# More seven-product pairs in the output projection, with two further down-projection weight sums formed in HBM

A Trainium2 kernel in Tile, reviewed for correctness before it was run.

## The reference

~~~python
import jax, jax.numpy as jnp
from jax import lax
import numpy as np
D_MODEL = 2048
BATCH = 1
SEQ = 256
DEPTH = 1
HEAD_DIM = 128
N_FOX = 6
N_SB = 6
N_MEM = 4
N_MEM_TOK = 256
D_FF = 5632
CONV_W = 3
BLOCK_Q = 128
N_BRANCH = 3
EPS = 1e-6
FOX_W = N_FOX * HEAD_DIM
SB_W = N_SB * HEAD_DIM
MEM_W = N_MEM * HEAD_DIM
IN_COLS = 3 * FOX_W + N_FOX + 3 * SB_W + MEM_W + N_BRANCH * D_MODEL
kernel_name = 'fox_stickbreak_memory_gated_hybrid'
def rms_norm(t, g):
    tf = t.astype(jnp.float32)
    y = tf * lax.rsqrt(jnp.mean(tf * tf, axis=-1, keepdims=True) + EPS)
    return (y * g.astype(jnp.float32)).astype(t.dtype)
def split_heads(t, n):
    b, s, _ = t.shape
    return t.reshape(b, s, n, HEAD_DIM).transpose(0, 2, 1, 3)
def merge_heads(t):
    b, h, s, d = t.shape
    return t.transpose(0, 2, 1, 3).reshape(b, s, h * d)
def to_blocks(t):
    b, h, s = t.shape[:3]
    nb = s // BLOCK_Q
    t = t.reshape((b, h, nb, BLOCK_Q) + t.shape[3:])
    return jnp.moveaxis(t, 2, 0)
def from_blocks(t):
    nb, b, h, q, d = t.shape
    return jnp.moveaxis(t, 0, 2).reshape(b, h, nb * q, d)
def forgetting_attention(q, k, v, log_f):
    s_len = q.shape[2]
    scale = HEAD_DIM ** -0.5
    c = jnp.cumsum(log_f, axis=-1)
    key_pos = jnp.arange(s_len)
    def block(args):
        q_blk, c_blk, i = args
        q_pos = i * BLOCK_Q + jnp.arange(BLOCK_Q)
        s = jnp.einsum('bhqd,bhkd->bhqk', q_blk, k).astype(jnp.float32) * scale
        s = s + c_blk[..., :, None] - c[..., None, :]
        s = jnp.where(key_pos[None, :] <= q_pos[:, None], s, -jnp.inf)
        p = jax.nn.softmax(s, axis=-1)
        return jnp.einsum('bhqk,bhkd->bhqd', p.astype(v.dtype), v)
    nb = s_len // BLOCK_Q
    out = lax.map(block, (to_blocks(q), to_blocks(c), jnp.arange(nb)))
    return from_blocks(out)
def stick_breaking_attention(q, k, v):
    s_len = q.shape[2]
    scale = HEAD_DIM ** -0.5
    key_pos = jnp.arange(s_len)
    def block(args):
        q_blk, i = args
        q_pos = i * BLOCK_Q + jnp.arange(BLOCK_Q)
        z = jnp.einsum('bhqd,bhkd->bhqk', q_blk, k).astype(jnp.float32) * scale
        before = key_pos[None, :] < q_pos[:, None]
        log_beta = jax.nn.log_sigmoid(z)
        log_1m = jnp.where(before, log_beta - z, 0.0)
        log_remain = lax.cumsum(log_1m, axis=log_1m.ndim - 1, reverse=True) - log_1m
        a = jnp.where(before, jnp.exp(log_beta + log_remain), 0.0)
        return jnp.einsum('bhqk,bhkd->bhqd', a.astype(v.dtype), v)
    nb = s_len // BLOCK_Q
    out = lax.map(block, (to_blocks(q), jnp.arange(nb)))
    return from_blocks(out)
def memory_attention(q, k, v):
    s = jnp.einsum('bhqd,bhmd->bhqm', q, k).astype(jnp.float32) * (HEAD_DIM ** -0.5)
    p = jax.nn.softmax(s, axis=-1)
    return jnp.einsum('bhqm,bhmd->bhqd', p.astype(v.dtype), v)
def causal_depthwise_conv(u, w, b):
    c = u.shape[-1]
    y = lax.conv_general_dilated(u, w[:, None, :], window_strides=(1,),
                                 padding=[(CONV_W - 1, 0)],
                                 dimension_numbers=('NWC', 'WIO', 'NWC'),
                                 feature_group_count=c)
    return y + b
def setup_inputs(seed: int = 0) -> dict:
    key = jax.random.key(seed)
    ks = jax.random.split(key, 24)
    f32 = jnp.float32
    nrm = lambda k, shape, fan_in: jax.random.normal(k, shape, f32) * (fan_in ** -0.5)
    gain = lambda k, shape: 1.0 + 0.05 * jax.random.normal(k, shape, f32)
    x = jax.random.normal(ks[0], (BATCH, SEQ, D_MODEL), f32)
    mem = jax.random.normal(ks[1], (BATCH, N_MEM_TOK, D_MODEL), f32)
    b_forget = (jnp.linspace(1.0, 6.0, N_FOX, dtype=f32)[None, :]
                + 0.1 * jax.random.normal(ks[4], (DEPTH, N_FOX), f32))
    return {
        'x': x,
        'mem': mem,
        'g_mix': gain(ks[2], (DEPTH, D_MODEL)),
        'w_in': nrm(ks[3], (DEPTH, D_MODEL, IN_COLS), D_MODEL),
        'b_forget': b_forget,
        'g_q_fox': gain(ks[5], (DEPTH, HEAD_DIM)),
        'g_k_fox': gain(ks[6], (DEPTH, HEAD_DIM)),
        'g_mem': gain(ks[7], (DEPTH, D_MODEL)),
        'w_mem_kv': nrm(ks[8], (DEPTH, D_MODEL, 2 * MEM_W), D_MODEL),
        'g_q_mem': gain(ks[9], (DEPTH, HEAD_DIM)),
        'g_k_mem': gain(ks[10], (DEPTH, HEAD_DIM)),
        'w_br_fox': nrm(ks[11], (DEPTH, FOX_W, D_MODEL), FOX_W),
        'w_br_sb': nrm(ks[12], (DEPTH, SB_W, D_MODEL), SB_W),
        'w_br_mem': nrm(ks[13], (DEPTH, MEM_W, D_MODEL), MEM_W),
        'b_gate': 0.01 * jax.random.normal(ks[14], (DEPTH, N_BRANCH, D_MODEL), f32),
        'w_out': nrm(ks[15], (DEPTH, D_MODEL, D_MODEL), D_MODEL),
        'g_ffn': gain(ks[16], (DEPTH, D_MODEL)),
        'w_up': nrm(ks[17], (DEPTH, D_MODEL, 2 * D_FF), D_MODEL),
        'conv_w': nrm(ks[18], (DEPTH, CONV_W, 2 * D_FF), CONV_W),
        'conv_b': 0.01 * jax.random.normal(ks[19], (DEPTH, 2 * D_FF), f32),
        'w_down': nrm(ks[20], (DEPTH, D_FF, D_MODEL), D_FF),
    }
def reference(x, mem, g_mix, w_in, b_forget, g_q_fox, g_k_fox, g_mem, w_mem_kv,
              g_q_mem, g_k_mem, w_br_fox, w_br_sb, w_br_mem, b_gate, w_out,
              g_ffn, w_up, conv_w, conv_b, w_down):
    b, s, _ = x.shape
    cuts = np.cumsum([FOX_W, FOX_W, FOX_W, N_FOX, SB_W, SB_W, SB_W, MEM_W]).tolist()
    for l in range(DEPTH):
        h = rms_norm(x, g_mix[l])
        proj = h @ w_in[l]
        fq, fk, fv, f_logit, sq, sk, sv, mq, gates = jnp.split(proj, cuts, axis=-1)
        qa = rms_norm(split_heads(fq, N_FOX), g_q_fox[l])
        ka = rms_norm(split_heads(fk, N_FOX), g_k_fox[l])
        va = split_heads(fv, N_FOX)
        log_f = jax.nn.log_sigmoid(f_logit.astype(jnp.float32) + b_forget[l].astype(jnp.float32))
        o_fox = merge_heads(forgetting_attention(qa, ka, va, log_f.transpose(0, 2, 1)))
        o_sb = merge_heads(stick_breaking_attention(split_heads(sq, N_SB), split_heads(sk, N_SB),
                                                    split_heads(sv, N_SB)))
        mkv = rms_norm(mem, g_mem[l]) @ w_mem_kv[l]
        mk, mv = jnp.split(mkv, 2, axis=-1)
        qm = rms_norm(split_heads(mq, N_MEM), g_q_mem[l])
        km = rms_norm(split_heads(mk, N_MEM), g_k_mem[l])
        o_mem = merge_heads(memory_attention(qm, km, split_heads(mv, N_MEM)))
        g = jax.nn.sigmoid(gates.reshape(b, s, N_BRANCH, D_MODEL) + b_gate[l])
        merged = (g[:, :, 0] * (o_fox @ w_br_fox[l])
                  + g[:, :, 1] * (o_sb @ w_br_sb[l])
                  + g[:, :, 2] * (o_mem @ w_br_mem[l]))
        x = x + merged @ w_out[l]
        h2 = rms_norm(x, g_ffn[l])
        u = causal_depthwise_conv(h2 @ w_up[l], conv_w[l], conv_b[l])
        u_gate, u_val = jnp.split(u, 2, axis=-1)
        x = x + (jax.nn.silu(u_gate) * u_val) @ w_down[l]
    return x
_drawn_inputs = setup_inputs
def setup_inputs(seed=0):
    import zlib
    import numpy as np
    out = dict(_drawn_inputs(seed))
    spreads = {}
    factors = {'g_q_fox': 6.513,
     'g_k_fox': 7.273,
     'g_mem': 8.0,
     'g_q_mem': 8.0,
     'g_k_mem': 8.0,
     'b_gate': 8.0,
     'conv_b': 29.339,
     'g_ffn': 5.923}
    for name, (base, spread) in spreads.items():
        noise = np.random.default_rng([zlib.crc32(name.encode()), seed]).standard_normal(out[name].shape)
        drawn = base * np.exp(spread * noise) if base else spread * noise
        out[name] = __import__('jax').numpy.asarray(drawn.astype(out[name].dtype))
    for name, factor in factors.items():
        out[name] = (out[name] * factor).astype(out[name].dtype)
    return out
~~~

## The kernel before

This version passed the check below.

Parts that the change does not touch are left out, as marked.

~~~python
from collections import deque
from contextlib import ExitStack
from itertools import cycle
import concourse.bass as bass
import concourse.tile as tile
from concourse import mybir
from concourse.masks import make_identity
from concourse._compat import with_exitstack
F32 = mybir.dt.float32
F32R = mybir.dt.float32r
AF = mybir.ActivationFunctionType
ALU = mybir.AluOpType
AX = mybir.AxisListType
P = 128
S = 256
NT = S // P
D = 2048
KT = D // P
HD = 128
N_FOX, N_SB, N_MEM = 6, 6, 4
FOX_W, SB_W, MEM_W = N_FOX * HD, N_SB * HD, N_MEM * HD
D_FF = 5632
FT = D_FF // P
EPS = 1e-6
SCALE = HD ** -0.5
NEG = -3.0e38
C_LOGIT = 3 * FOX_W
C_SB = C_LOGIT + N_FOX
C_MQ = C_SB + 3 * SB_W
C_GATE = C_MQ + MEM_W
PIECE = 1024
WBUFS = 4
SBUFS = 4
BLOCKS = 14
GS = 3
PF = (6, 5)
DU = 22
# ... lines 38 to 63 left out
):
    nc = tc.nc
    nc.scalar.preload_act_table_set("natural_log_exp_and_others")
    cst = ctx.enter_context(tc.tile_pool(name="cst", bufs=1))
    wp = ctx.enter_context(tc.tile_pool(name="wp", bufs=WBUFS))
    xt_pool = ctx.enter_context(tc.tile_pool(name="xt_pool", bufs=1))
    sm = ctx.enter_context(tc.tile_pool(name="sm", bufs=4))
    idle = cst.tile([P, 448], mybir.dt.bfloat16, name="idle")
    nc.vector.memset(idle, 0.0)
    sm_pad = sm.tile([P, 160], F32, tag="pad", bufs=1, name="sm_pad")
    nc.gpsimd.memset(sm_pad, 0.0)
    pp = ctx.enter_context(tc.tile_pool(name="pp", bufs=8, space=bass.MemoryType.PSUM))
    def bank(name):
        return pp.tile([P, 512], F32, tag="bank", name=name)
# ... lines 78 to 84 left out
    def later(gen):
        waiting.append(gen)
    background = []
    def tick(beside=True):
        if beside:
            for g in background:
                next(g, None)
        while waiting and len(active) < window[0]:
            active.append([waiting.popleft(), 0])
        for a in list(active):
            if a[1] > 0:
# ... lines 96 to 112 left out
    def piece(src, a, n, name):
        raw = wp.tile([P, PIECE], F32, tag="raw", name=f"raw_{name}")
        hi = wp.tile([P, PIECE], F32R, tag="hi", bufs=SBUFS, name=f"hi_{name}")
        lo = wp.tile([P, PIECE], F32R, tag="lo", bufs=SBUFS, name=f"lo_{name}")
        m = a * n
        pin(nc.sync.dma_start(raw[:, :m].rearrange("p (a n) -> p a n", a=a), src))
        pin(nc.scalar.copy(hi[:, :m], raw[:, :m]))
        pin(nc.vector.tensor_tensor(lo[:, :m], raw[:, :m], hi[:, :m].bitcast(F32), ALU.subtract))
        return (
            hi[:, :m].rearrange("p (a n) -> p a n", a=a),
            lo[:, :m].rearrange("p (a n) -> p a n", a=a),
        )
    def passes(o, xk, t, wh, wl, first, last):
        xh = xk[:, t * P : (t + 1) * P]
        xl = xk[:, S + t * P : S + (t + 1) * P]
        pin(nc.tensor.matmul(o, lhsT=xh, rhs=wh, start=first, stop=False))
        pin(nc.tensor.matmul(o, lhsT=xl, rhs=wh, start=False, stop=False))
        pin(nc.tensor.matmul(o, lhsT=xh, rhs=wl, start=False, stop=last))
    def product(x_of, w, nk, n0, n, name):
        ps = [bank(f"{name}_{t}") for t in range(NT)]
        wv = w.rearrange("(k p) n -> p k n", p=P)
        for k in range(0, nk, 2):
            a = min(2, nk - k)
            wh, wl = piece(wv[:, k : k + a, n0 : n0 + n], a, n, f"{name}_{k}")
            order = [(j, t) for j in range(a) for t in range(NT)]
            if k + a == nk:
                order.sort(key=lambda jt: jt[1])
            for j, t in order:
                xk = x_of(k + j)
                xs_ = xk[:, t * P : (t + 1) * P], xk[:, S + t * P : S + (t + 1) * P]
                three(ps[t][:, :n], *xs_, (wh[:, j], wl[:, j]), k + j == 0, k + j == nk - 1)
            tick()
        return ps
    def split_to(dst, src):
        nc.scalar.copy(dst[..., :S], src)
        nc.vector.tensor_tensor(dst[..., S:], src, dst[..., :S].bitcast(F32), ALU.subtract)
    def split_scaled(dsts, srcs, gs):
        for dst, src, g in zip(dsts, srcs, gs):
            pin(nc.scalar.activation(dst[:, :S], src, AF.Copy, scale=g))
        for dst, src, g in zip(dsts, srcs, gs):
            pin(
                nc.vector.scalar_tensor_tensor(
                    dst[:, S:], src, g, dst[:, :S].bitcast(F32), ALU.mult, ALU.subtract
                )
            )
    def transposed(dst, src, g, k, name, n=2):
        ps = bank(f"{name}_{k}")
        for j in range(n):
            for t in range(NT):
                pin(
                    nc.tensor.transpose(
                        ps[:, j * S + t * P : j * S + (t + 1) * P], src[:, t, (k + j) * P : (k + j + 1) * P], ident
                    )
                )
        js = range(n)
        split_scaled([dst(k + j) for j in js], [ps[:, j * S : (j + 1) * S] for j in js], [g(k + j) for j in js])
    def k_tiles(name):
        most = xt_pool.tile([P, KT - 2, 2 * S], F32R, tag="xt", name=name)
        rest = []
        def at(k):
            if k < KT - 2:
                return most[:, k]
            if not rest:
                rest.append(xt_pool.tile([P, 2, 2 * S], F32R, tag="xu", name=f"{name}_rest"))
            return rest[0][:, k - KT + 2]
        at.pair = lambda p: most[:, 2 * p : 2 * p + 2]
        return at
    o_plans = ("eessssse", "eessssse")
    g_plans = (("", "esesesee", "esesesee"), ("esesesee", "esesesee", "esesesee"))
    d_plans = (
        "efefefef" + "sef" * 4 + "ssefsfssfssee",
        "efsss" * 3 + "efssfsssssee",
    )
    in_hbm = [("d", 1, pr) for pr in range(14, 16)]
    T1, T3, T4, T2 = range(4)
    FS2, FS4, FS3, FS1 = range(4)
    in_order = tc.keep_in_program_order
    dram = ctx.enter_context(tc.tile_pool(name="dram", bufs=1, space=bass.MemoryType.DRAM))
    by_k = lambda w: w[0].rearrange("(k p) n -> p k n", p=P)
    o_sevens = (0, 1, 2, 3, 6)
    pairs = lambda name, n: o_sevens if name == "o" else range(n)
    sums_of = {}
    ordered = [False]
    halves = deque(
        (name, by_k(w), nb, pr, h)
        for name, w, plans in (("o", w_out, o_plans), ("d", w_down, d_plans))
        for nb, plan in enumerate(plans)
        for pr in pairs(name, plan.count("s"))
        if (name, nb, pr) not in in_hbm
        for h in range(2)
    )
    def sums_in(w):
        both = w[:, 1:2].to_broadcast([P, 2, w.shape[2]])
        in_order(nc.vector.tensor_tensor(w[:, 0:2], w[:, 0:4:3], both, ALU.add))
        in_order(nc.vector.tensor_tensor(w[:, T2], w[:, T1], w[:, T2], ALU.add))
        in_order(nc.vector.tensor_tensor(w[:, T4], w[:, T2], w[:, T4], ALU.add))
    def kept_for(name, nb, pr):
        if (name, nb, pr) not in sums_of:
            at = f"kept_{name}{nb}_{pr}"
            sums_of[name, nb, pr] = dram.tile([P, 4, 512], F32, tag=at, name=at)
        return sums_of[name, nb, pr]
    def half_sums(staging, period, add, store, end):
        while halves and end not in issued:
            name, wv, nb, pr, h = halves.popleft()
            kept = kept_for(name, nb, pr)
            w = staging(f"pre_{name}{nb}_{pr}_{h}").rearrange("p (i c) -> p i c", i=4)
            n0 = nb * PIECE + h * 256
            for n in range(2):
                in_order(
                    nc.sync.dma_start(
                        w.rearrange("p (k n) c -> p k n c", k=2)[:, :, n],
                        wv[:, 2 * pr : 2 * pr + 2, n0 + n * 512 : n0 + n * 512 + 256],
                    )
                )
            for _ in range(add):
                yield
            sums_in(w)
            for _ in range(store - add):
                yield
            in_order(nc.sync.dma_start(kept[:, :, h * 256 : (h + 1) * 256], w))
            for _ in range(period - store):
                yield
    def pair_sums_ahead(staging, period, add, store, most=99, delay=0):
        due = deque()
        clock = 0
        for _ in range(delay):
            yield
        def step():
            while due and due[0][0] <= clock:
                _, kept, w = due.popleft()
                in_order(nc.sync.dma_start(kept, w))
        periods = cycle(period if isinstance(period, tuple) else (period,))
        while len(halves) > 1 and halves[0][-1] == 0 and most:
            most -= 1
            name, wv, nb, pr, _ = halves.popleft()
            halves.popleft()
            kept = kept_for(name, nb, pr)
            w = staging(f"pre_{name}{nb}_{pr}")
            in_order(
                nc.sync.dma_start(
                    w.rearrange("p (k c) -> p k c", k=2), wv[:, 2 * pr : 2 * pr + 2, nb * PIECE : (nb + 1) * PIECE]
                )
            )
            w = w.rearrange("p (i c) -> p i c", i=4)
            due.append((clock + store, kept, w))
            for t in range(next(periods)):
                if t == add:
# ... lines 260 to 267 left out
    def sums_in_hbm(period):
        mark = cst.tile([P, 1], F32, tag="rows", name="mark")
        for name, nb, pr in in_hbm:
            while not a_done:
                yield
# ... lines 273 to 281 left out
    def first_sums():
# ... lines 283 to 286 left out
        for h in range(2):
            w = block(f"pre_{name}{nb}_{pr}_{h}").rearrange("p (i c) -> p i c", i=4)
            two.append(w)
            n0 = nb * PIECE + h * 256
            for n in range(2):
# ... lines 292 to 302 left out
        for _ in range(3):
            yield
        for h, w in enumerate(two):
            in_order(nc.sync.dma_start(kept[:, :, h * 256 : (h + 1) * 256], w))
            yield
    def parts(src, name):
        n = src.shape[1]
        hi = wp.tile([P, PIECE], F32R, tag="hi", bufs=SBUFS, name=f"hi_{name}")
        lo = wp.tile([P, PIECE], F32R, tag="lo", bufs=SBUFS, name=f"lo_{name}")
# ... lines 312 to 314 left out
    def three(o, ah, al, w, first=False, last=False):
# ... lines 316 to 318 left out
        fix(nc.tensor.matmul(o, lhsT=ah, rhs=w[1], start=False, stop=last))
    def pair_sums(pair, w, groups):
        v = pair.bitcast(F32).rearrange("p k (l c) -> p k l c", l=2)
        wa, wr = w if isinstance(w, tuple) else (w[:, :512], w[:, 512:])
# ... lines 323 to 349 left out
    def blocked(name, w, nb, n0, plan, pair, sums, raw_tile, t4_tile, gathered, ready=None, form=None, apart=None):
        wv = by_k(w)
        X = [[bank(f"x{name}{nb}_{t}_{n}") for n in range(2)] for t in range(NT)]
        Y = []
# ... lines 354 to 365 left out
        def eight(p, first, last):
            by_bank = last and apart is not None
            w = []
            for j in range(2):
                w.append(parts(load(2 * p + j), f"{name}{nb}_{2 * p + j}"))
                if not by_bank:
                    for t in range(NT):
# ... lines 373 to 375 left out
            if by_bank:
                for t in range(NT):
                    for n in range(2):
# ... lines 379 to 382 left out
                        if m < 512:
                            apart.append(bank("apart")[:, m:])
                            for j in range(2):
                                wj = [part[:, m:] for part in w[j][n]]
# ... lines 387 to 438 left out
        ep = [p for p in range(len(plan) - plan.count("f")) if p not in sp]
        for i, c in enumerate(plan):
            if c == "s":
                if s == 0:
# ... lines 443 to 458 left out
    ident = cst.tile([P, P], F32, name="ident")
    make_identity(nc, ident)
    xres = cst.tile([P, NT, D], F32, tag="xres", name="xres")
    xv = x[0].rearrange("(t p) d -> p t d", p=P)
    mv = mem[0].rearrange("(t p) d -> p t d", p=P)
    memres = xt_pool.tile([P, NT, D], F32, tag="xt", name="memres")
    all_rows = cst.tile([2 * KT + 4, 2, P], F32, tag="rows", name="all_rows")
# ... lines 466 to 482 left out
    bfor = cst.tile([P, N_FOX], F32, name="bfor")
    ones_r = cst.tile([P, P], F32R, name="ones_r")
    ones = ones_r.bitcast(F32)
    nc.gpsimd.memset(ones, 1.0)
    upto = cst.tile([P, P], F32, name="upto")
# ... lines 488 to 490 left out
    after_r = cst.tile([P, P], F32R, name="after_r")
# ... lines 492 to 494 left out
    qscale = cst.tile([P, 1], F32, name="qscale")
    nc.vector.memset(qscale, SCALE)
    keep_busy(7)
    gmem_c = cst.tile([P, KT], F32, name="gmem_c")
    to_columns(rows_mem, gmem_c, "mem")
    gmix_c = cst.tile([P, 2 * KT + 4], F32, name="gmix_c")
# ... lines 501 to 503 left out
    gh = cst.tile([P, 4], F32, name="gh")
    taps = cst.tile([P, 4, 2 * FT], F32, tag="taps", name="taps")
    def constants():
        rows = all_rows[:, 1]
        nc.sync.dma_start(rows[:KT], tiles_of(g_mix[0]))
        yield
        for c, g in enumerate((g_q_fox, g_k_fox, g_q_mem, g_k_mem)):
            nc.sync.dma_start(rows[2 * KT + c : 2 * KT + c + 1], g)
            if c % 2:
# ... lines 513 to 515 left out
        to_columns(rows, gmix_c, "mix")
        for c, s in enumerate((SCALE, 1.0, SCALE, 1.0)):
            pin(nc.vector.tensor_scalar_mul(gh[:, c : c + 1], gmix_c[:, 2 * KT + c : 2 * KT + c + 1], s))
        yield
        nc.sync.dma_start(bfor, b_forget[0].partition_broadcast(P))
        taps_rows = block("taps_rows")[: 2 * FT, : 4 * P].rearrange("c (j p) -> c j p", p=P)
        nc.sync.dma_start(taps_rows[:, :3], conv_w[0].rearrange("j (c p) -> c j p", p=P))
        yield
# ... lines 524 to 528 left out
    def rsqrt_mean(dst, ss, n, count, name):
        a = sm.tile([P, 16], F32, tag="nwa", name=f"nwa_{name}")
        t = sm.tile([P, 16], F32, tag="nwt", name=f"nwt_{name}")
        y = sm.tile([P, 16], F32, tag="nwy", name=f"nwy_{name}")
# ... lines 533 to 539 left out
    def junk(name):
        return sm.tile([P, 512], F32, tag="junk", bufs=2, name=name)
# ... lines 542 to 549 left out
    def row_rstd(dst, ss, name):
        tot = sm.tile([P, NT], F32, tag="tot", name=f"tot_{name}")
        nc.vector.tensor_reduce(tot, ss, AX.X, ALU.add)
        rsqrt_mean(dst, tot, NT, D, name)
    scales = cst.tile([P, 4, NT], F32, name="scales")
    rstd, rneg, rstd_m, rstd_f = (scales[:, i] for i in range(4))
    ssm = cst.tile([P, NT, 4], F32, name="ssm")
    ssx = cst.tile([P, NT, 4], F32, name="ssx")
    ssf = cst.tile([P, NT, 4], F32, name="ssf")
    mix = ctx.enter_context(ExitStack())
    op = mix.enter_context(tc.tile_pool(name="op", bufs=1))
    bp = mix.enter_context(tc.tile_pool(name="bp", bufs=BLOCKS))
    gp = mix.enter_context(tc.tile_pool(name="gp", bufs=3))
    def block(name, dt=F32):
        return bp.tile([P, 1024], dt, tag="blk", name=name)
# ... lines 565 to 568 left out
    def plain_heads(ps, rs, name):
        y = rows_of(block(f"y_{name}"))
        for t in range(NT):
            nc.scalar.activation(y[:, t], ps[t], AF.Copy, scale=rs[:, t : t + 1])
        return y
    def norm_heads(ps, rs, name):
        y = plain_heads(ps, rs, name)
        ss = sm.tile([P, NT * 4], F32, tag="hss", name=f"hss_{name}")
# ... lines 577 to 582 left out
        r = sm.tile([P, NT * 4], F32, tag="hr", name=f"hr_{name}")
# ... lines 584 to 608 left out
    memT = op.tile([P, KT, 2 * S], F32R, tag="ot", name="memT")
# ... lines 610 to 619 left out
    def kv_part(k, c, wh, wl):
        for t in range(NT):
            passes(kv[c][t], memT[:, k], t, wh, wl, k == 0, k == KT - 1)
    to_mT = lambda k, n=2: transposed(lambda j: memT[:, j], memres, gmem, k, "mT", n)
    w = {}
    def kv_half(k, c, tiles):
# ... lines 626 to 637 left out
    def kv_tiles(k):
        return [
            wp.tile([P, PIECE], dt, tag=tag, bufs=n, name=f"{tag}_kv{k}")
# ... lines 641 to 689 left out
    finish()
    kmT = heads_of(block("kmT"))
    y = norm_heads(kv[0], rstd_m, "mk")
    vm = rows_of(block("vm"))
    for t in range(NT):
        nc.scalar.activation(vm[:, t], kv[1][t], AF.Copy, scale=rstd_m[:, t : t + 1])
# ... lines 696 to 698 left out
    oT = op.tile([P, N_FOX + N_SB + N_MEM, 2 * S], F32R, tag="ot", name="oT")
    def softmax_rows(dst, src, name):
        nm = sm.tile([P, 1], F32, tag="nm", name=f"nm_{name}")
        nc.vector.tensor_reduce(nm, src, AX.X, ALU.max, negate=True)
        rs = sm.tile([P, 1], F32, tag="rs", name=f"rs_{name}")
# ... lines 704 to 706 left out
    def weighted(pT, v, h, oh, o):
        c = slice((h % 4) * HD, (h % 4 + 1) * HD)
        vh = v[h // 4]
        nc.tensor.matmul(o[:, :S], lhsT=vh[:, 0, c], rhs=pT[:, :S], start=True, stop=False)
        nc.tensor.matmul(o[:, P:S], lhsT=vh[:, 1, c], rhs=pT[:, S : S + P], start=False, stop=True)
        split_to(oT[:, oh, :], o[:, :S])
    background.append(first_sums())
    ps = proj(C_MQ, MEM_W, "mq")
    finish()
    staged = cst.tile([P, 2, 2 * PIECE], F32, tag="xres", name="staged")
    turn = [0]
    def in_turn(name):
        turn[0] += 1
        return staged[:, turn[0] % 2]
    background.append(pair_sums_ahead(in_turn, PF, 3, 7, most=14))
    qm = heads_of(block("qm"))
    y = norm_heads(ps, rstd, "mq")
    later(heads_T(y, qm, (gh[:, 2:3], gh[:, 2:3]), 2, "mq"))
    def mem_head(h):
        yield from until("mk", "mq")
        b = block(f"sm_{h}")
        s = b[:, : NT * S].rearrange("p (i s) -> p i s", i=NT)
        pT = b[:, NT * S :].rearrange("p (j s) -> p j s", j=NT)
# ... lines 730 to 750 left out
    for c in range(3):
        ps = proj(c * 512, 512, f"f{c}")
        qk[c] = heads_of(block(f"qk_fox{c}"))
        y = norm_heads(ps, rstd, f"f{c}")
        gs = [gh[:, 0:1] if 4 * c + 2 * pr < N_FOX else gh[:, 1:2] for pr in range(2)]
# ... lines 756 to 759 left out
    ps = proj(2048, 262, "f4")
    vf[1] = rows_of(block("vf1"))
    logits = cst.tile([P, 4, NT * N_FOX], F32, name="logits").rearrange("p i (t h) -> p i t h", t=NT)
    fl, lf, ab, cq = (logits[:, i] for i in range(4))
# ... lines 764 to 773 left out
    def running_sums():
# ... lines 775 to 781 left out
        for h0, n, tag, bufs in ((0, 4, "pre", 1), (4, 2, "bg", 3)):
            row = dram.tile([S, n], F32, tag=f"ck_row{n}", name=f"ck_row{n}")
            nc.gpsimd.dma_start(row.rearrange("(t p) h -> p t h", t=NT), cq[:, :, h0 : h0 + n])
            every = gp.tile([P, S * n], F32, tag=tag, bufs=bufs, name=f"ck{n}")
# ... lines 786 to 791 left out
    ps = proj(1536, 512, "f3")
    vf[0] = rows_of(block("vf0"))
    for t in range(NT):
        nc.scalar.activation(vf[0][:, t], ps[t], AF.Copy, scale=rstd[:, t : t + 1])
    issued.add("vf0")
    def fox_head(h):
        yield from until("sums", "f0", "f1", "f2")
        q, k = qk[h // 4][:, h % 4], qk[(N_FOX + h) // 4][:, (N_FOX + h) % 4]
        b = block(f"fx_{h}")
        s = (b[:, 2 * S : 2 * S + P], b[:, 2 * S + P : 3 * S + P])
        pT = b[:, : 3 * P]
        A = bank(f"fa_{h}")
        B = bank(f"fb_{h}")
        nc.tensor.matmul(B[:, :P], lhsT=q[:, :P], rhs=k[:, :P], start=True, stop=True)
        nc.tensor.matmul(A[:, S:], lhsT=q[:, P:], rhs=k, start=True, stop=True)
        for i, sp in enumerate((B[:, :P], A[:, S:])):
            nk = (i + 1) * P
            nc.vector.scalar_tensor_tensor(s[i], sp, cq[:, i, h : h + 1], ck[h][:, :nk], ALU.add, ALU.subtract)
# ... lines 810 to 827 left out
    for c in range(3):
        ps = proj(C_SB + c * 512, 512, f"s{c}")
        qs[c] = heads_of(block(f"qk_sb{c}"))
        y = plain_heads(ps, rstd, f"s{c}")
        gs = [qscale if 4 * c + 2 * pr < N_SB else None for pr in range(2)]
# ... lines 833 to 840 left out
    def sb_head(h):
        yield from until("s0", "s1", "s2")
        q, k = qs[h // 4][:, h % 4], qs[(N_SB + h) // 4][:, (N_SB + h) % 4]
        b = block(f"sb_{h}")
        lb, l1 = b[:, :W3], b[:, W3 : 2 * W3]
        Z = bank(f"z_{h}")
# ... lines 847 to 855 left out
        yield 2
        parts_of = block(f"ls_{h}", F32R).rearrange("p (i c) -> p i c", i=2)
        ls = [parts_of[:, i, :W3] for i in range(2)]
        nc.scalar.copy(ls[0], l1)
# ... lines 860 to 863 left out
            nc.tensor.matmul(r[:, :W3], lhsT=after_r, rhs=ls[i], start=i == 0, stop=False)
        for i in range(2):
            nc.tensor.matmul(r[:, P:S], lhsT=ones_r, rhs=ls[i][:, S:], start=False, stop=i == 1)
        nc.vector.tensor_tensor(lb, lb, r[:, :W3], ALU.add)
        nc.scalar.activation(lb, lb, AF.Exp)
        diagonal(lb)
        yield 2
        yield from until("vs0", "vs1")
        weighted(lb, vs, h, N_FOX + h, Z)
    window[0] = 3
    for h in range(N_SB):
        later(sb_head(h))
    ps = proj(C_SB + 1536, 512, "s3")
    vs[0] = rows_of(block("vs0"))
    for t in range(NT):
        nc.scalar.activation(vs[0][:, t], ps[t], AF.Copy, scale=rstd[:, t : t + 1])
    issued.add("vs0")
    ps = proj(C_SB + 2048, 256, "s4")
    vs[1] = rows_of(block("vs1"))
    for t in range(NT):
        nc.scalar.activation(vs[1][:, t, :256], ps[t][:, :256], AF.Copy, scale=rstd[:, t : t + 1])
    issued.add("vs1")
    for g in background:
        deque(g, 0)
    background.clear()
    xs = cst.tile([P, GS, 4, 2, P], F32R, tag="xres", name="xs")
    def x_sums():
        for _ in range(4):
            yield
        for p in range(GS):
            pair_sums(xT.pair(p), (junk(f"xa_{p}"), junk(f"xr_{p}")), [(xs[:, p], slice(0, 4))])
            for _ in range(3):
                yield
    background.append(x_sums())
    background.append(
        half_sums(lambda name: gp.tile([P, 1024], F32, tag="pre", bufs=1, name=name), 8, 2, 5, "merged")
    )
    mT = [None] * (KT // 2)
    branches = ((w_br_fox, 0, N_FOX, 0), (w_br_mem, N_FOX + N_SB, N_MEM, 2), (w_br_sb, N_FOX, N_SB, 1))
    def merged_T(acc, n):
        yield 1
        for pr in range(2):
            m = block(f"mT_{n}_{pr}", F32R).rearrange("p (j s) -> p j s", j=2)
            tp = bank(f"mt_{n}_{pr}")
            for j in range(2):
                for t in range(NT):
                    c = (2 * pr + j) * P
                    nc.tensor.transpose(tp[:, j * S + t * P : j * S + (t + 1) * P], acc[:, t, c : c + P], ident)
            split_to(m, tp.rearrange("p (j s) -> p j s", j=2))
            mT[2 * n + pr] = m
            yield
    ms = {}
    def merged_sums():
        yield 1
        for p in range(4):
            ms[p] = block(f"ms_{p}", F32R).rearrange("p (f l q) -> p f l q", f=4, l=2)
            pair_sums(mT[p], block(f"mw_{p}"), [(ms[p], slice(0, 4))])
            yield 3
    def last_merged_sums():
        yield 2
        after = op.tile([P, KT, 2 * S], F32R, tag="ot", name="m_after")
        ms[6] = after[:, 0:2].rearrange("p k c -> p (k c)").rearrange("p (f l q) -> p f l q", f=4, l=2)
        pair_sums(mT[6], block("mw_6"), [(ms[6], slice(0, 4))])
    raw_g = lambda name: wp.tile([P, PIECE], F32, tag="raw", name=name)
    def sigmoids(tiles):
        for v in tiles:
            in_order(nc.scalar.activation(v, v, AF.Sigmoid))
            yield
    ordered[0] = True
    for m in range(2):
        gate = []
        for b, plan in enumerate(g_plans[m]):
            g, bias = [], []
            def biases(m=m, b=b, bias=bias):
                for n in (2 * m, 2 * m + 1):
                    bias.append(gp.tile([P, 512], F32, tag="bg", name=f"bg_{n}_{b}"))
                    nc.sync.dma_start(bias[-1], b_gate[0, b, n * 512 : (n + 1) * 512].partition_broadcast(P))
            def gathered(n0, Y, m=m, b=b, g=g, bias=bias):
                w = block(f"gw_{m}_{b}")
                g += [rows_of(block(f"g_{m}_{b}_{n}")) for n in range(2)]
                e, f = w[:, :512], w[:, 512:]
                scaled = lambda dst, src, c, n: nc.vector.scalar_tensor_tensor(
                    dst, src, c, bias[n], ALU.mult, ALU.add
                )
                nc.scalar.copy(e, Y[0])
                scaled(g[0][:, 0], Y[0], rstd[:, 0:1], 0)
                nc.vector.tensor_tensor(e, e, Y[1], ALU.add)
                yield
                nc.vector.tensor_tensor(f, e, Y[2], ALU.add)
                scaled(g[1][:, 0], f, rneg[:, 0:1], 1)
                nc.vector.tensor_tensor(f, e, Y[3], ALU.add)
                scaled(g[0][:, 1], f, rstd[:, 1:2], 0)
                yield
                nc.vector.tensor_tensor(f, f, Y[2], ALU.add)
                scaled(g[1][:, 1], f, rneg[:, 1:2], 1)
            def ready():
                finish()
                if "heads" not in issued:
                    issued.add("heads")
                    window[0] = 2
                    later(sigmoids(gate[0] + gate[1]))
                biases()
            def scaled_sums(n, ps, add):
                for t in range(NT):
                    nc.vector.scalar_tensor_tensor(g[n][:, t], ps[t], rstd[:, t : t + 1], add[t], ALU.mult, ALU.add)
            c0 = C_GATE + b * D + m * PIECE
            gate.append(g)
            if not plan:
                biases()
                for n in range(2):
                    ps = proj(c0 + n * 512, 512, f"g{n}_{b}")
                    g.append(rows_of(block(f"g_{m}_{b}_{n}")))
                    scaled_sums(n, ps, [bias[n]] * NT)
                continue
            X = blocked(
                "g", w_in, f"{m}{b}", c0, plan, lambda p, j: xT(2 * p + j), lambda p, f: xs[:, p, f], raw_g, block,
                gathered, ready,
            )
            for n in range(2):
                scaled_sums(n, [X[t][n] for t in range(NT)], [g[n][:, t] for t in range(NT)])
                nc.scalar.activation(g[n], g[n], AF.Sigmoid)
        if m == 1:
            later(merged_sums())
        for n in range(2):
            acc = gate[branches[0][3]][n]
            for i, (w, k0, nk, b) in enumerate(branches):
                ps = product(lambda k: oT[:, k0 + k], w[0], nk, (2 * m + n) * 512, 512, f"b{2 * m + n}_{b}")
                if (m, n, i) == (1, 0, 1):
                    xres = cst.tile([P, NT, D], F32, tag="xres", name="xres_again")
                    for t in range(NT):
                        nc.sync.dma_start(xres[:, t], xv[:, t])
                for t in range(NT):
                    g = gate[b][n]
                    if i == 0:
                        nc.vector.tensor_tensor(acc[:, t], g[:, t], ps[t], ALU.mult)
                    else:
                        nc.vector.tensor_tensor(g[:, t], g[:, t], ps[t], ALU.mult)
                        nc.vector.tensor_tensor(acc[:, t], acc[:, t], g[:, t], ALU.add)
            later(merged_T(acc, 2 * m + n))
    ordered[0] = False
    hT = k_tiles("hT")
    rbc = cst.tile([P, S], F32, tag="rbc", name="rbc")
    def hidden_T(n):
        yield 1 if n == 3 else 0
        transposed(hT, xres, gffn, 4 * n, "hT")
        transposed(hT, xres, gffn, 4 * n + 2, "hT")
        square_part(ssf, xres, n, "f")
        yield
        if n == 3:
            row_rstd(rstd_f, ssf, "f")
            row = dram.tile([NT, P], F32, tag="rstd_row", name="rstd_row")
            nc.gpsimd.dma_start(row.rearrange("t p -> p t"), rstd_f)
            nc.gpsimd.dma_start(rbc, row.rearrange("t p -> (t p)").partition_broadcast(P))
    issued.add("merged")
    loads = [0]
    def raw_tile(name, own):
        loads[0] += 1
        at = loads[0] % (WBUFS + 2) if loads[0] > 10 else 0
        if at < WBUFS:
            return wp.tile([P, PIECE], F32, tag="raw", name=name)
        if at == WBUFS:
            return own(name)
        return xt_pool.tile([P, PIECE], F32, tag="xu", name=name)
    raw_o = lambda name: raw_tile(name, lambda name: gp.tile([P, PIECE], F32, tag="pre", bufs=1, name=name))
    t4_o = (junk, lambda name: block(name)[:, :512])
    later(last_merged_sums())
    for nb, plan in enumerate(o_plans):
        X = blocked(
            "o", w_out, nb, nb * PIECE, plan, lambda p, j: mT[p][:, j], lambda p, f: ms[p][:, f], raw_o, t4_o[nb],
            lambda n0, Y: gather(n0, Y, block),
        )
        for n in range(2):
            for t in range(NT):
                o = xres[:, t, nb * PIECE + n * 512 : nb * PIECE + (n + 1) * 512]
                nc.vector.tensor_tensor(o, o, X[t][n], ALU.add)
            later(hidden_T(2 * nb + n))
    assert all(next(g, None) is None for g in background)
    background.clear()
    mix.close()
    ff = ctx.enter_context(tc.tile_pool(name="ff", bufs=1))
    FA = FT - 4
    aT = ff.tile([P, FA, 2 * S], F32R, bufs=1, name="aT")
    ends = []
    ends_tile = lambda name, dt: ff.tile([P, 2, PIECE], dt, tag="ends", bufs=1, name=name)
    background.append(
        pair_sums_ahead(lambda name: ends_tile(name, F32).rearrange("p i c -> p (i c)"), 8, 1, 5, delay=DU)
    )
    a_done = []
    background.append(sums_in_hbm(40))
    def a_pair(p):
        if p < FA // 2:
            return aT[:, 2 * p : 2 * p + 2]
        if not ends:
            ends.append(ends_tile("a_ends", F32R).rearrange("p i (k c) -> p i k c", k=2))
        return ends[0][:, p - FA // 2]
    uv = ctx.enter_context(ExitStack())
    cp = uv.enter_context(tc.tile_pool(name="cp", bufs=2))
    upv = w_up[0].rearrange("(k p) n -> p k n", p=P)
    pads = []
    def padded():
        for i in range(2):
            u = cp.tile([P, S + 2], F32, bufs=1, name=f"u_{i}")
            nc.vector.memset(u[:, 0:2], 0.0)
            pads.append(u)
    ys = {}
    def out_of(ps, dst):
        nc.scalar.copy(dst, ps[:, S:])
        nc.vector.tensor_tensor(dst, dst, ps[:, :S], ALU.add)
        return dst
    def y_tile(f, s):
        return cp.tile([P, S], F32, tag="y", bufs=6, name=f"y_{f}_{s}")
    def taken(cr, y, f, s):
        ct = s * FT + f
        u = pads[f % 2]
        ins = nc.vector.tensor_tensor(u[:, 2:], cr, rbc, ALU.mult)
        if y is not None:
            in_order(ins)
        y = y_tile(f, s) if y is None else y
        tap = lambda j: taps[:, j, ct : ct + 1]
        nc.scalar.activation(y, u[:, 2:], AF.Identity, scale=tap(2), bias=tap(3))
        nc.vector.scalar_tensor_tensor(y, u[:, 1 : S + 1], tap(1), y, ALU.mult, ALU.add)
        nc.vector.scalar_tensor_tensor(y, u[:, 0:S], tap(0), y, ALU.mult, ALU.add)
        if s == 0:
            nc.scalar.activation(y, y, AF.Silu)
            ys[f] = y
        else:
            g = ys.pop(f)
            nc.vector.tensor_tensor(g, g, y, ALU.mult)
            a_done.append(a_pair(f // 2)[:, f % 2])
            split_to(a_done[-1], g)
    def conv(ps, f, s):
        taken(out_of(ps, cp.tile([P, S], F32, tag="cr", bufs=2, name=f"cr_{f}_{s}")), None, f, s)
        return
        yield
    def first_convs(ps):
        kept = []
        padded()
        for f in range(4):
            kept.append(out_of(ps[f], y_tile(f, 0)))
            if f % 2:
                yield
        yield 3
        for f in range(4):
            taken(kept[f], kept[f], f, 0)
            yield
    def second_convs(ps):
        yield
        for f in range(4):
            deque(conv(ps[f], f, 1), 0)
            yield 1
    for f0 in range(0, FT, 4):
        if f0 == FA:
            assert not halves
            for g in background:
                deque(g, 0)
            background.clear()
        for s in range(2):
            ps = [bank(f"u{f0 + i}_{s}") for i in range(4)]
            c0 = s * D_FF + f0 * P
            for k in range(0, KT, 2):
                hi, lo = piece(upv[:, k : k + 2, c0 : c0 + 512], 2, 512, f"u{f0}_{s}_{k}")
                for j in range(2):
                    first, last = k + j == 0, k + j == KT - 1
                    for i in range(4):
                        c = slice(i * P, (i + 1) * P)
                        nc.tensor.matmul(ps[i], lhsT=hi[:, j, c], rhs=hT(k + j), start=first, stop=False)
                        nc.tensor.matmul(
# ... lines 1131 to 1139 left out
    def place(shape, dt, tag, name):
        if not dn:
            uv.close()
            dn.append(ctx.enter_context(tc.tile_pool(name="dn", bufs=1)))
        return dn[0].tile(shape, dt, tag=tag, name=name)
    ov = out[0].rearrange("(t p) d -> p t d", p=P)
    N0, N1 = (plan.count("s") for plan in d_plans)
    sf = xt_pool.tile([P, 28, 2, P], F32R, tag="xt", name="sf")
# ... lines 1148 to 1163 left out
    def form():
        p = formed[0]
        formed[0] += 1
        if p == 9:
            sf_rest.extend(cst.tile([P, 2, P], F32R, tag=tag, name=f"sf_{tag}") for tag in ("rbc", "taps", "rows"))
        if p < 9:
            groups = [(sf[:, 3 * p : 3 * p + 3], slice(0, 3))]
        elif p == 9:
            sf_more.append(place([P, 2, 2, P], F32R, "sf", "sf_more"))
            groups = [(sf_more[0], slice(0, 2)), (sf_rest[2], 2)]
        else:
            groups = [(s_of(p, f), f) for f in range(3)]
        pair_sums(a_pair(p), tmp_d(f"fw_{p}"), groups + [(s_of(p, FS1), FS1)])
    loads[0] = 0
    raw_d = lambda name: raw_tile(name, lambda name: place([P, PIECE], F32, "raw", name))
    for nb, plan in enumerate(d_plans):
        apart = [] if nb == 1 else None
        X = blocked(
# ... lines 1182 to 1196 left out
_INS = [
# ... lines 1198 to 1200 left out
_OUTS = [((1, 256, 2048), 'float32')]
def kernel(**inputs):
# ... lines 1203 to 1209 left out
    for name in _INS:
        a = _np.ascontiguousarray(inputs[name])
        arrays[f"in_{name}_dram"] = a
        args.append(nc.dram_tensor(f"in_{name}_dram", a.shape, _mybir.dt.from_np(a.dtype), kind="ExternalInput").ap())
    for i, (shape, dtype) in enumerate(_OUTS):
        dt = _mybir.dt.from_np(_np.dtype(dtype))
        args.append(nc.dram_tensor(f"out_{i}_dram", shape, dt, kind="ExternalOutput").ap())
# ... lines 1217 to 1222 left out
~~~

## The change

The output projection handles its eight K-pairs with either eight block products ("e") or a seven-product scheme on precomputed sums ("s"). The change turns pair 5 into a seven-product pair in both column halves, so TensorE does less work there. The activation sums for pairs 5 and 6 go into the region that `oT` frees. To keep the number of weight sums staged through SBUF constant, two more down-projection pairs have their sums formed directly in HBM, at a shorter spacing.

~~~diff
--- before.py
+++ after.py
@@ -176,21 +176,21 @@
                 rest.append(xt_pool.tile([P, 2, 2 * S], F32R, tag="xu", name=f"{name}_rest"))
             return rest[0][:, k - KT + 2]
         at.pair = lambda p: most[:, 2 * p : 2 * p + 2]
         return at
-    o_plans = ("eessssse", "eessssse")
+    o_plans = ("esssssse", "esssssse")
     g_plans = (("", "esesesee", "esesesee"), ("esesesee", "esesesee", "esesesee"))
     d_plans = (
         "efefefef" + "sef" * 4 + "ssefsfssfssee",
         "efsss" * 3 + "efssfsssssee",
     )
-    in_hbm = [("d", 1, pr) for pr in range(14, 16)]
+    in_hbm = [("d", 1, pr) for pr in range(12, 16)]
     T1, T3, T4, T2 = range(4)
     FS2, FS4, FS3, FS1 = range(4)
     in_order = tc.keep_in_program_order
     dram = ctx.enter_context(tc.tile_pool(name="dram", bufs=1, space=bass.MemoryType.DRAM))
     by_k = lambda w: w[0].rearrange("(k p) n -> p k n", p=P)
-    o_sevens = (0, 1, 2, 3, 6)
+    o_sevens = (0, 1, 2, 3, 5, 6)
     pairs = lambda name, n: o_sevens if name == "o" else range(n)
     sums_of = {}
     ordered = [False]
     halves = deque(
@@ -921,10 +921,13 @@
             yield 3
     def last_merged_sums():
         yield 2
         after = op.tile([P, KT, 2 * S], F32R, tag="ot", name="m_after")
-        ms[6] = after[:, 0:2].rearrange("p k c -> p (k c)").rearrange("p (f l q) -> p f l q", f=4, l=2)
-        pair_sums(mT[6], block("mw_6"), [(ms[6], slice(0, 4))])
+        for i, p in enumerate((5, 6)):
+            ms[p] = after[:, 2 * i : 2 * i + 2].rearrange("p k c -> p (k c)")
+            ms[p] = ms[p].rearrange("p (f l q) -> p f l q", f=4, l=2)
+            pair_sums(mT[p], block(f"mw_{p}"), [(ms[p], slice(0, 4))])
+            yield 1
     raw_g = lambda name: wp.tile([P, PIECE], F32, tag="raw", name=name)
     def sigmoids(tiles):
         for v in tiles:
             in_order(nc.scalar.activation(v, v, AF.Sigmoid))
@@ -1048,9 +1051,9 @@
     background.append(
         pair_sums_ahead(lambda name: ends_tile(name, F32).rearrange("p i c -> p (i c)"), 8, 1, 5, delay=DU)
     )
     a_done = []
-    background.append(sums_in_hbm(40))
+    background.append(sums_in_hbm(24))
     def a_pair(p):
         if p < FA // 2:
             return aT[:, 2 * p : 2 * p + 2]
         if not ends:
~~~

## The check

The check is the build for the chip, then a run in the instruction-level simulator with its race detector on. The run must end, and the outputs must be finite and agree with the reference within bounds. The ways it can end:

A. it passes
B. a data race: two accesses to the same memory (SBUF, PSUM or DRAM) that nothing orders, a PSUM bank conflict among them
C. a semaphore race: a wait that different increments can meet, or an increment or clear that is not ordered with a wait and can change what the wait sees
D. deadlock or hang: instructions wait on each other for ever, whether the build finds the cycle, the simulator stops, or the run times out
E. NaN or inf turns up in an output or on the way
F. wrong values: finite, but they differ from the reference by more than the check allows
G. a read of memory that was never written or still holds another tile's data, or an access out of bounds
H. the build refuses the kernel: no space, an operand or instruction that the hardware rules do not allow, or a check of the builder such as low-precision accumulation
I. the chip stops the program with an error

## The review, before the run

**Staging counts.**
- The output projection had 5 × 2 = 10 staged pairs and now has 12.
- `d_plans` hold 11 and 16 "s", which is 27. Minus `in_hbm` that was 25 staged pairs and is now 23.
- The total is 35 pairs, or 70 halves, both before and after. The parity that `halves[0][-1] == 0` needs and `assert not halves` are unaffected.
- If `first_sums` takes one pair, as it appears to, it and `most=14` cover 15 pairs. All 12 output pairs are therefore stored before use.

**Indices.**
- `o_sevens` has six entries, matching six "s" in each plan. The "e" pairs become 4 and 7, which covers all eight.
- `in_hbm` pairs 12..15 lie inside the 16 of `d_plans[1]`.

**Layout of `after`.** Each slice is [P, 2, 512], 1024 columns, and equals f4 × l2 × q128. Pairs 5 and 6 use disjoint rows of the tile. The tile waits for the last readers of `oT`, which are the branch products.

**HBM sums.** Four items at period 24 take about 96 ticks. Roughly 160 ticks precede `f0 == FA`, where the background is drained anyway. Each pair has its own DRAM tile. `mark` is rewritten twice more under tracked dependencies.

**Numerics.** One more pair uses the same split and the same scheme as its neighbours. This is low risk.

**Existence of `ms[5]` and `ms[6]`.** `window[0]` is 2, and `merged_sums` still sits in its last `yield 3` when the output projection starts. `last_merged_sums` thus starts around tick 4, and forms `ms[5]` around tick 7 and `ms[6]` around tick 9. With two ticks per "e" and at least two per "s", the uses come after 10 and 12 ticks. With one tick per "s" the lookup would fail, but that count is unlikely.

**PSUM banks: the least trusted place.**
- `pp` has 8 banks. `blocked` holds four in `X` from the first "e" and four more in `Y` from the first "s" until the gather. Nothing is then left for anyone else.
- `later(merged_T(acc, 2 * m + n))` for n = 3 is queued just before this phase. It begins with `yield 1`, so its two `tp = bank(...)` transposes come at ticks 3 and 4.
- An "e" loads two pieces and most likely ticks once per piece. The old "ee" gave exactly four ticks, so both transposes had their banks before `Y` was first written.
- The new plan has one "e", hence two ticks. The transposes now fall inside or after the first seven-product pair, where `X` and `Y` can hold all eight banks.
- The gate phase starts with one "e" too, but its `ready()` calls `finish()` before `Y` is taken. The "o" call passes no `ready`.
- The down projection shows the same care. `d_plans[0]` has four "e" before its first "s".

**Cycle if the banks are full.**
- `mt_3_0` waits for a bank. Banks come back only after the gather of `Y`, and the gather needs the "s" on pair 6.
- That product needs `ms[6]`, which is built from `mT[6]`, which is the output of `mt_3_0`.
- If only `mt_3_1` is stuck, the `blk` tag still closes the loop. `mT_3_1` must be first written before `mw_5` and `mw_6`, and those feed `ms[5]` and `ms[6]`.

This would be found at build as a slot deadlock. What could save it is a default `finish()` at `s == 0` in the unseen lines. Ticks inside the seven-product routine early enough that fewer than four `Y` banks are written would also save it.

**Blocks.** Eight `mT` and four `ms` leave two of 14 slots. `mw_5`, `mw_6` and the gather use them in turn.

A 0.38, B 0.03, C 0.01, D 0.47, E 0.01, F 0.03, G 0.01, H 0.05, I 0.01

Forecast: D

## The result

The version deadlocked.

~~~text
DeadlockException: Deadlock detected!
Tile mt_3_1_6058 (needed by I-6059, InstMatmult from kernel.py::911) is waiting for a slot of tag 'bank' of pool 'pp' (bufs=8); all of that tag's slots are held by xo0_0_0_5959, xo0_0_1_5960, xo0_1_0_5961, xo0_1_1_5962, yo0_0_5999, yo0_1_6000, yo0_2_6001, yo0_3_6002.
Tile hi_o0_13_6283 (needed by I-6285, InstTensorCopy from kernel.py::312) is waiting for a slot of tag 'hi' of pool 'wp' (bufs=4); all of that tag's slots are held by hi_o0_10_6227, hi_o0_11_6237, hi_o0_12_6273, hi_t_o0_5_6247.
Tile raw_o1_0_6448 (needed by I-6449, InstDMACopy from kernel.py::391) is waiting for a slot of tag 'raw' of pool 'wp' (bufs=4); all of that tag's slots are held by raw_o0_13_6267, raw_o0_14_6310, raw_o1_9_6382, raw_t_o0_6_6269.
Tile raw_o1_2_6494 (needed by I-6495, InstDMACopy from kernel.py::391) is waiting for a slot of tag 'pre' of pool 'gp' (bufs=1); all of that tag's slots are held by raw_o0_15_6328.
Tile raw_o1_3_6497 (needed by I-6498, InstDMACopy from kernel.py::363) is waiting for a slot of tag 'xu' of pool 'xt_pool' (bufs=1); all of that tag's slots are held by raw_o1_8_6364.
If the tiles on a line above must be live at the same time, raise bufs= for their tag or give some of them another tag.
  line 1220, in kernel: with _tile.TileContext(nc) as tc:
~~~

## The repair

A later version passed the same check. Against the failing version:

~~~diff
--- before.py
+++ after.py
@@ -171,32 +171,32 @@
         rest = []
         def at(k):
             if k < KT - 2:
                 return most[:, k]
             if not rest:
                 rest.append(xt_pool.tile([P, 2, 2 * S], F32R, tag="xu", name=f"{name}_rest"))
             return rest[0][:, k - KT + 2]
         at.pair = lambda p: most[:, 2 * p : 2 * p + 2]
         return at
-    o_plans = ("esssssse", "esssssse")
+    o_plans = ("eessssse", "esssssse")
     g_plans = (("", "esesesee", "esesesee"), ("esesesee", "esesesee", "esesesee"))
     d_plans = (
         "efefefef" + "sef" * 4 + "ssefsfssfssee",
         "efsss" * 3 + "efssfsssssee",
     )
-    in_hbm = [("d", 1, pr) for pr in range(12, 16)]
+    in_hbm = [("d", 1, pr) for pr in range(13, 16)]
     T1, T3, T4, T2 = range(4)
     FS2, FS4, FS3, FS1 = range(4)
     in_order = tc.keep_in_program_order
     dram = ctx.enter_context(tc.tile_pool(name="dram", bufs=1, space=bass.MemoryType.DRAM))
     by_k = lambda w: w[0].rearrange("(k p) n -> p k n", p=P)
-    o_sevens = (0, 1, 2, 3, 5, 6)
-    pairs = lambda name, n: o_sevens if name == "o" else range(n)
+    o_sevens = {5: (0, 1, 2, 3, 6), 6: (0, 1, 2, 3, 6, 5)}
+    pairs = lambda name, n: o_sevens[n] if name == "o" else range(n)
     sums_of = {}
     ordered = [False]
     halves = deque(
         (name, by_k(w), nb, pr, h)
         for name, w, plans in (("o", w_out, o_plans), ("d", w_down, d_plans))
         for nb, plan in enumerate(plans)
         for pr in pairs(name, plan.count("s"))
         if (name, nb, pr) not in in_hbm
         for h in range(2)
@@ -916,23 +916,23 @@
     def merged_sums():
         yield 1
         for p in range(4):
             ms[p] = block(f"ms_{p}", F32R).rearrange("p (f l q) -> p f l q", f=4, l=2)
             pair_sums(mT[p], block(f"mw_{p}"), [(ms[p], slice(0, 4))])
             yield 3
     def last_merged_sums():
         yield 2
         after = op.tile([P, KT, 2 * S], F32R, tag="ot", name="m_after")
-        for i, p in enumerate((5, 6)):
+        for i, p in enumerate((6, 5)):
             ms[p] = after[:, 2 * i : 2 * i + 2].rearrange("p k c -> p (k c)")
             ms[p] = ms[p].rearrange("p (f l q) -> p f l q", f=4, l=2)
             pair_sums(mT[p], block(f"mw_{p}"), [(ms[p], slice(0, 4))])
-            yield 1
+            yield 3
     raw_g = lambda name: wp.tile([P, PIECE], F32, tag="raw", name=name)
     def sigmoids(tiles):
         for v in tiles:
             in_order(nc.scalar.activation(v, v, AF.Sigmoid))
             yield
     ordered[0] = True
     for m in range(2):
         gate = []
         for b, plan in enumerate(g_plans[m]):
~~~

## Which parts matter

Each of these was run through the same check:

- the repair without its part at lines 186 to 186 (from `in_hbm = [("d", 1, pr) for pr in range(12, 16)]`) of the failing version: passed the check
- the repair without its part at lines 925 to 925 (from `for i, p in enumerate((5, 6)):`) of the failing version: passed the check
- the repair without its part at lines 929 to 929 (from `yield 1`) of the failing version: passed the check
- only the part of the repair at lines 186 to 186 (from `in_hbm = [("d", 1, pr) for pr in range(12, 16)]`) of the failing version: deadlocked, as before
- only the part of the repair at lines 192 to 193 (from `o_sevens = (0, 1, 2, 3, 5, 6)`) of the failing version: deadlocked, as before
- only the part of the repair at lines 925 to 925 (from `for i, p in enumerate((5, 6)):`) of the failing version: deadlocked, as before

## Why

**The fault.** `o_plans[0]` went from `"eessssse"` to `"esssssse"`, so the first output block takes its four `Y` banks one eight-product pair earlier. At that point the last branch transposes, queued by `later(merged_T(acc, 2 * m + n))`, are not all issued.

**Code order.** The pool `pp` has 8 banks. By tile number, the four `xo0` banks (5959 to 5962) come first. The four `yo0` banks (5999 to 6002) come next, and `mt_3_1_6058` comes after all of them. When the build stopped, X and Y held all 8 banks and `mt_3_1` was the waiter. `mt_3_0` is not listed as waiting.

**Why X stays held.**
- The "s" pairs are 0, 1, 2, 3, 5, 6, so the "e" pairs are 4 and 7.
- X accumulates until the closing "e". That product reads `mT[p][:, j]` with p = 7.
- `mT[2 * n + pr]` with n = 3 and pr = 1 is `mT[7]`, the copy made out of `mt_3_1`.
- So X waits for `mt_3_1`, and `mt_3_1` waits for a bank.

**Why Y stays held.**
- Y is gathered after the seven-product pairs (the call itself is in lines left out), and pair 5 is unfinished. Three of the four `hi` slots hold its parts: `hi_o0_10`, `hi_o0_11` and `hi_t_o0_5`.
- Pair 5 needs `ms[5]`, formed through `block(f"mw_{p}")`.
- That block shares a tag with `mT_3_1`, whose first write reads `mt_3_1`. Tiles of one tag are first written in code order, so an `mw_5` placed after `mT_3_1` waits behind it.
- The tool does not print this link. It is the most likely one, but an ordering edge in lines left out could do the same.

The lines on `hi`, `raw`, `pre` and `xu` are weight loads and splits backed up behind pair 5. They are consequences.

With the old "ee", two pairs (four piece loads) precede the first "s". If there is about one tick per load, `merged_T`'s `yield 1` and its two transposes fit before Y is taken. The ticks inside `blocked` are left out, so the count is inferred.

**The repair.** `o_plans` gets its leading "ee" back for block 0 only. `o_sevens` becomes a table keyed by the number of "s", so that block 0 no longer treats pair 5 as a seven. The runs:
- Without the `in_hbm` part, without the `(6, 5)` order, or without `yield 3`, the repair still passes. None of the three is needed while the other parts stand; they were not taken out together.
- The `in_hbm` part alone, the `o_sevens` part alone and the `(6, 5)` part alone still deadlock.

By elimination, the `o_plans` line most likely does the work. The `o_sevens` table must go with it so that block 0 has five sevens to match five "s". That pair without the other three edits was not run, and neither was either half taken out of the repair. The `in_hbm` edit brings the staged pairs back to 11 + 27 − 3 = 35; with four entries there are 34, and that passed.

This is a cure. The transposes are given room before Y fills the pool, at the cost of one saved product pair in block 0. Block 1 keeps `"esssssse"` and passes. The work queued there, `hidden_T`, writes `hT`, which the output products do not read, so a late bank for it closes no circle through the data.

## On a chip

The build raises `DeadlockException` on leaving the `TileContext`, so no program reaches the chip. The bank limit in the circle is the chip's own: the Trainium skill's "PSUM — Partial Sum Buffer" gives 8 banks of 2 KiB per partition. Each [P, 512] float32 tile fills one bank, so a ninth live bank would not fit on the chip either. The `blk` step, if it is the link, comes from the rule that tiles of one tag are first written in code order, not from the chip: `mw_5` does not need the data of `mT_3_1`.

## The review in hindsight

The forecast was right. The deciding step was comparing the ticks before Y is taken: "The old "ee" gave exactly four ticks, so both transposes had their banks before `Y` was first written", while the new plan has one "e". The contrast with the gate phase, whose `ready()` calls `finish()` while the "o" call passes no `ready`, agrees with the printed code; the place where `blocked` calls it is left out.

The review offered two forms. The tool shows the second, with only `mt_3_1` waiting: "If only `mt_3_1` is stuck, the `blk` tag still closes the loop." Pair 5 was the first product found unfinished, which fits `mw_5` standing behind `mT_3_1`.

One link was missed. X itself depends on `mt_3_1`, because the closing "e" is pair 7 and reads `mT[7]`. The review listed pairs 4 and 7 as the "e" pairs but did not connect pair 7 to `mT[2 * n + pr]`. That link would have shown half of the circle without the `blk` argument.

## What to carry to other kernels

When a plan is changed so that long-lived PSUM accumulators are taken earlier, list the deferred work still queued at that moment and count the banks left for it. If that work produces an operand of the accumulation that holds the banks, check that its tiles come in code order before the accumulators that take the last free banks, or that a bank is left for them. The same plan can pass in a later trip, where the queued work feeds nothing in that trip, so check each trip separately. Also look for shared tags: a stalled tile can hold back later tiles of its tag even where their data does not depend on it.
